# A change to a kernel

A Trainium2 kernel in raw Bass. Each change is traced through the code before it is run; then its result is given, and at the end why.

## The inputs

From the reference program:

~~~python
D_MODEL = 2048
BATCH = 1
SEQ = 256
DEPTH = 2
N_A_LAYERS = DEPTH // 2
N_B_LAYERS = DEPTH - N_A_LAYERS
S5_WIDTH = D_MODEL
S5_GROUP = 16
S5_GROUPS = S5_WIDTH // S5_GROUP
S5_STATE = 64
DT_MIN = 1e-3
DT_MAX = 1e-1
FOX_HEAD_DIM = 128
FOX_HEADS = D_MODEL // FOX_HEAD_DIM
FOX_WIDTH = FOX_HEADS * FOX_HEAD_DIM
Q_BLOCK = 128
RMS_EPS = 1e-6
NEG_INF = -1e30
F32 = jnp.float32
CHUNK = 64
EPS = 1e-6
NEG_INF_2 = -1e30
ROPE_BASE = 10000.0
RET_HEADS = 8
RET_DK = 128
RET_DV = 256
RET_QK_W = RET_HEADS * RET_DK
RET_V_W = RET_HEADS * RET_DV
MLA_HEADS = 16
MLA_Q_RANK = 512
MLA_KV_RANK = 512
MLA_NOPE = 128
MLA_ROPE = 64
MLA_DV = 128
MLA_V_W = MLA_HEADS * MLA_DV
N_BRANCH = 2
IN_SPLITS = (RET_QK_W, RET_QK_W, RET_V_W, RET_V_W, MLA_Q_RANK, MLA_KV_RANK, MLA_ROPE, MLA_V_W, N_BRANCH * D_MODEL)
D_IN = 2 * RET_QK_W + 2 * RET_V_W + MLA_Q_RANK + MLA_KV_RANK + MLA_ROPE + MLA_V_W + N_BRANCH * D_MODEL
_drawn_inputs = setup_inputs
def setup_inputs(seed=0):
    out = dict(first_inputs(seed))
    for name, value in second_inputs(seed + 1).items():
        if name != "x":
            out[name + "_2"] = value
    return out
def setup_inputs(seed=0):
    import zlib
    import numpy as np
    out = dict(_drawn_inputs(seed))
    spreads = {}
    factors = {'s5_a_re': 8.0,
     's5_b_glu': 8.0,
     'kv_norm': 3.648,
     'b_mod_2': 8.0,
     'g_norm_2': 8.0,
     'g_cq_2': 8.0,
     'g_ckv_2': 8.0,
     'w_uq_2': 5.787,
     'g_final_2': 2.82}
    for name, (base, spread) in spreads.items():
        noise = np.random.default_rng([zlib.crc32(name.encode()), seed]).standard_normal(out[name].shape)
        drawn = base * np.exp(spread * noise) if base else spread * noise
        out[name] = __import__('jax').numpy.asarray(drawn.astype(out[name].dtype))
    for name, factor in factors.items():
        out[name] = (out[name] * factor).astype(out[name].dtype)
    return out
~~~

## The kernel

This version passes the check below. Parts that the changes do not touch are left out, as marked.

~~~python
from contextlib import ExitStack
import math
import numpy as np
import concourse.bass as bass
from concourse import mybir
F32 = mybir.dt.float32
F32R = mybir.dt.float32r
I32 = mybir.dt.int32
ALU = mybir.AluOpType
ACT = mybir.ActivationFunctionType
AXX = mybir.AxisListType.X
P = 128
T = 256
D = 2048
KT = D // P
EPS = 1e-6
NEG = -1e30
GC, NS = 16, 64
PAIRS = D // GC // 2
CH = 4
NCH = T // CH
SG = 4
# ... lines 23 to 57 left out
for _l in range(2):
    VEC_AT[f"b_mod{_l}"] = KT * len(VECS) + 48 * _l
    VEC_AT[f"g_cq{_l}"] = KT * len(VECS) + 96 + 8 * _l
    VEC_AT[f"g_ckv{_l}"] = KT * len(VECS) + 96 + 8 * _l + 4
NVEC = KT * len(VECS) + 112
MAGIC = 1.5 * 2.0 ** 23
PI = float(np.float32(3.1415925))
TWO_PI_1 = 6.28125
# ... lines 66 to 72 stand in the diff
         [(f"{n}{l}", g) for l in range(2) for n, g in
          (("pre_l", 4), ("cq", 1), ("ckv", 1), ("mlagated", 4), ("retgated", 4), ("merged", 4))]
def running(pairs):
# ... lines 76 to 82 left out
SPLIT_BEFORE = running(SPLITS)
# ... lines 84 to 88 left out
def hybrid_program(nc, x_t, x_p, wstream, modstream, vecs, s5_adt, s5_b, s5_c, s5_cbd, s5_skip, fox_bf, positions,
                   eye, rope_inv, rope_swap, masks, decay, out):
    K = 1024
    BASE, TOP = 16512, 229344
    with ExitStack() as ctx:
        used = [BASE]
        def at(name, shape, dt, off):
            assert off + 4 * int(np.prod(shape[1:])) <= TOP, (name, off)
            return nc.alloc_sbuf_tensor_at(name, shape, dt, offset=off)
        def take(nbytes):
            o = used[0]
# ... lines 100 to 110 stand in the diff
        whi = [at(f"whi{i}", [P, BW], F32R, o_hi + i * 8 * K) for i in range(SPL)]
        wlo = [at(f"wlo{i}", [P, BW], F32R, o_lo + i * 8 * K) for i in range(SPL)]
        modw = [at(f"modw{i}", [P, MODW], F32, o_mod + i * 4 * K) for i in range(2)]
        modacc = at("modacc", [P, MODW], F32, o_macc)
        w1, w2, w3 = (at(f"w{i + 1}", [P, KT, T], F32, o_w[i]) for i in range(3))
        stg = at("stg", [P, 2, 4, T], F32, o_stg)
        ident = at("ident", [P, P], F32, take(512))
        part = at("part", [P, P], F32, take(512))
        ones_1 = at("ones_1", [P, 1], F32, take(32))
# ... lines 120 to 126 stand in the diff
        gsc = at("gsc", [P, KT], F32, take(64))
# ... lines 128 to 134 stand in the diff
        sm = [at(f"sm{i}", [P, PAIRS], F32, o_w[2] + K + i * 256) for i in range(12)]
        s5c = at("s5c", [P, 16, PAIRS], F32, o_trig)
        s5braw = [at(f"s5braw{i}", [P, 2, PAIRS // SG, GC], F32, o_w[2] + 12 * K + i * 2 * K) for i in range(2)]
        cbd = at("cbd", [P, 2, PAIRS // SG, 2 * GC], F32, o_w[2] + 28 * K)
# ... lines 139 to 155 stand in the diff
        smx = at("smx", [P, 2, 384], F32, o_stg)
        ptx = at("ptx", [P, 2, 384], F32, o_stg + 3 * K)
        vtx = at("vtx", [P, 2, T], F32, o_stg + 6 * K)
        rvt = at("rvt", [P, 2, 2, T], F32, o_stg + 3 * K)
        cqr = at("cqr", [P, 4, T], F32, o_cr)
        ckr = at("ckr", [P, 4, T], F32, o_cr + 4 * K)
        cqs = at("cqs", [P, 4, 2, T], F32R, o_h)
        cks = at("cks", [P, 4, 2, T], F32R, o_h + 8 * K)
        qkv_b = at("qkv_b", [P, 12, T], F32, o_cr)
        stg_tiles = at("stg_tiles", [P, 8, T], F32, o_stg)
        zsig = at("zsig", [P, 4, T], F32, o_cr + 6 * K)
        angs = [at(f"angs{i}", [P, T], F32, o_stg + i * K) for i in range(4)]
# ... lines 168 to 174 stand in the diff
            if name not in sems:
                sems[name] = ctx.enter_context(nc.semaphore(name))
            return sems[name]
# ... lines 178 to 196 left out
        def group(buf):
            return lambda g: buf[:, 4 * g:4 * g + 4, :]
        def vcol(name):
            return lambda i: vec[:, VEC_AT[name] + i:VEC_AT[name] + i + 1]
        def stg_half(g):
            return stg[:, g % 2, :, :]
# ... lines 203 to 208 left out
            def link(ins):
                n[0] += 1
                ins.then_inc(s, 1)
                eng.wait_ge(s, n[0])
# ... lines 213 to 241 left out
        def pieces(key, j):
# ... lines 243 to 245 left out
            first, last = key[1][:2] == "uq" and j == 0, key[1][:3] == "ukv" and j == nb - 1
# ... lines 247 to 251 left out
        def by_pair(first, ps, each):
            ap = s5c[:, first:first + 2, ps] if each else s5c[:, first:first + 1, ps]
            n = ps.stop - ps.start
            return ap.rearrange("p r (m c) -> p r m c", c=1).to_broadcast([P, 2, n, GC])
        def twice(ap):
# ... lines 257 to 264 stand in the diff
        def _(sp):
            sp.dma_start(adt[:, :, :], s5_adt).then_inc(sem("adt_loaded"), 16)
            for g in range(4):
                sp.dma_start(h[:, 4 * g:4 * g + 4, :], x_p[:, 4 * g:4 * g + 4, :]).then_inc(x_loaded[g], 16)
            for dst, src in ((vec[:, :], vecs), (ident[:, :], eye), (swaps[:, :, :], rope_swap), (invf[:, :], rope_inv),
                             (bfv[:, :], fox_bf)):
                sp.dma_start(dst, src).then_inc(params_loaded, 16)
            for n in range(2):
                sp.dma_start(raw[n][:, :], wstream[n]).then_inc(raw_loaded[n], 16)
            sp.dma_start(skipd[:, :, :], s5_skip).then_inc(sem("skip_loaded"), 16)
# ... lines 275 to 289 left out
            sp.dma_start(out, w1[:, :, :]).then_inc(sem("result_stored"), 16)
            sp.wait_ge(sem("result_stored"), 16)
        @block.gpsimd
# ... lines 293 to 299 stand in the diff
                if g + 1 < SG:
                    pool.wait_ge(sem("s5_w0"), g)
                    pool.dma_start(s5braw[(g + 1) % 2][:, :, :, :], s5_b[:, :, group_pairs(g + 1), :]
                                   ).then_inc(sem(f"b_again{g - 1}"), 16)
                pool.wait_ge(sem("k_done"), 4 * g)
# ... lines 305 to 311 stand in the diff
                pool.dma_start(modw[s][:, :], src).then_inc(mod_loaded[s], 16)
            for c in range(len(MOD_JOBS)):
                if c == 0:
# ... lines 315 to 321 left out
        def _(act):
            link = linked(act, "act_step")
            def split_hi(n, s):
                slot = s % RAW
                act.wait_ge(raw_loaded[slot], n * 4 + (16 - 4 * slot))
                act.activation(whi[s % SPL][:, :], raw[slot][:, :], ACT.Copy).then_inc(w_hi_done, 1)
# ... lines 328 to 333 left out
            def project(key, side=None):
                b0 = JOBS[key][0]
                def one(j, s):
                    piece, whole = pieces(key, j)
                    for t, par, _, q in tiles_of(key, j, s):
# ... lines 339 to 344 left out
                        if positive(j, t - 1):
                            act.wait_ge(acc_summed, t - 1)
                        act.activation(acctmp[:, par % 2, :], acc[par % 2][:, T:2 * T], ACT.Copy).then_inc(acc_low_copied, 1)
# ... lines 348 to 354 left out
                    act.wait_ge(sem("v_ready"), CH)
# ... lines 356 to 371 left out
            def split_x(name, src, dst, tiles):
                if tiles:
                    act.wait_ge(acc_done, tiles)
                for g in range(SPLIT_GROUPS[name]):
                    if name in STAGED_BEFORE:
                        act.wait_ge(x_staged, STAGED_BEFORE[name] + g + 1)
                    act.activation(dst[:, 4 * g:4 * g + 4, 0, :], src(g), ACT.Copy).then_inc(x_hi_done, 1)
# ... lines 379 to 382 left out
            def attend_slot(a0, k, heads):
                if k + 1 < heads:
                    i, a = k + 1, a0 + k + 1
                    act.wait_ge(sem("att_max"), a + 1)
                    for n, (lo, hi) in enumerate(((0, 128), (128, 384))):
                        last = act.activation(smx[:, i % 2, lo:hi], smx[:, i % 2, lo:hi], ACT.Exp,
                                              bias=stat[:, i % 2, 2 + n:3 + n], accum_out=stat[:, i % 2, 4 + n:5 + n])
                    last.then_inc(sem("att_exp"), 1)
                if 0 <= k - 1 < heads:
# ... lines 392 to 396 left out
                    act.activation(vtx[:, i % 2, :], bank[3][:, 0:256], ACT.Copy).then_inc(sem("att_copied"), 1)
# ... lines 398 to 404 left out
            for g in range(4):
                act.wait_ge(x_loaded[g], 16)
                act.activation(group(w1)(g), group(h)(g), ACT.Square).then_inc(sem("pre0_square"), 1)
            act.wait_ge(params_loaded, 80)
            act.wait_ge(sem("pre0_square"), 4)
            for k in range(KT):
                last = act.activation(h[:, k, :], h[:, k, :], ACT.Copy, scale=vcol("norm_pre0")(k))
                if k % 4 == 3:
                    last.then_inc(sem("x_scaled"), 1)
            root("pre0")
            split_hi(0, 0)
            split_x("pre0", stg_half, xs, 0)
# ... lines 417 to 425 stand in the diff
                    act.wait_ge(sem("y_done"), 2 * g + b + 1)
                    k = 4 * g + 2 * b
                    act.activation(w1[:, k:k + 2, :], bank[4 + b][:, :].rearrange("p (a t) -> p a t", a=2), ACT.Copy
                                   ).then_inc(sem("y_copied"), 1)
            def take_b(g, i):
                d, r = divmod(i, 2)
                act.wait_ge(sem("b_turned"), 8 * g + i + 1)
                src = bank[4 + i % 2][:, :].rearrange("p (k n) -> p k n", k=4)
                for m in range(2):
                    last = act.activation(bt[:, d, r, :, 64 * m:64 * m + 64], src[:, :, 64 * m:64 * m + 64], ACT.Copy,
                                          scale=half_mask(m))
                last.then_inc(sem("bt_ready"), 1)
            def take_k(g):
                act.wait_ge(sem("k_done"), 4 * (g + 1))
                src = bank[2][:, :].rearrange("p (d k c) -> p d k c", d=CH, k=4)
                for m in range(2):
                    c = slice(GC * m, GC * m + GC)
                    last = act.activation(kc[:, g, :, :, c], src[:, :, :, c], ACT.Copy, scale=half_mask(m))
                last.then_inc(sem("k_copied"), 1)
            def spread_k(g):
# ... lines 446 to 448 left out
                else:
                    act.wait_ge(sem("k_copied"), SG)
                for j in range(4):
                    rows = slice(32 * j, 32 * j + 32)
                    last = act.activation(k128[rows, :, :, rows], kc[rows, g, :, :, :], ACT.Copy)
                last.then_inc(sem("k_spread"), 1)
            def keep_states(b):
# ... lines 456 to 462 stand in the diff
                if i == 0 and g:
                    take_e(g - 1)
# ... lines 465 to 469 left out
            def z_side(j):
                if j == 0:
                    take_e(SG - 1)
                if 1 <= j <= SG:
# ... lines 474 to 520 stand in the diff
                for i in range(4 * g, 4 * g + 4):
                    last = act.activation(w3[:, i, :], w3[:, i, :], ACT.Sigmoid, bias=vcol("b_glu")(i))
                last.then_inc(sem("glu_gate"), 1)
            def glu_side(j):
                if j < 4:
                    if j >= 2:
                        act.wait_ge(sem("z_used"), j - 1)
                    act.activation(stg_half(j), group(w2)(j), ACT.Sigmoid).then_inc(sem("z_gate"), 1)
# ... lines 529 to 535 left out
            for g in range(4):
# ... lines 537 to 539 left out
                act.activation(stg_half(g), group(h)(g), ACT.Square).then_inc(sq_done, 1)
# ... lines 541 to 543 left out
            act.wait_ge(x_lo_done, SPLIT_BEFORE["kv"] + 4)
# ... lines 545 to 554 left out
            def forget(j):
                if j == 0:
                    act.wait_ge(sem("forget_in"), 1)
                    link(act.activation(fcum[0:FOX_H, 1, :], fcum[0:FOX_H, 0, :], ACT.Abs))
                    act.activation(fcum[0:FOX_H, 1, :], fcum[0:FOX_H, 1, :], ACT.Exp, scale=-1.0).then_inc(sem("forget_exp"), 1)
# ... lines 560 to 691 left out
        def _(dve):
# ... lines 693 to 750 left out
            def split_x(name, src, dst, g):
                dve.wait_ge(x_hi_done, SPLIT_BEFORE[name] + g + 1)
                dve.tensor_tensor(out=dst[:, 4 * g:4 * g + 4, 1, :], in0=src(g), in1=dst[:, 4 * g:4 * g + 4, 0, :].bitcast(F32),
                                  op=ALU.subtract).then_inc(x_lo_done, 1)
# ... lines 755 to 794 left out
            def tt(out_, a, b, op):
                return dve.tensor_tensor(out=out_, in0=a, in1=b, op=op)
# ... lines 797 to 861 left out
            for g in range(5):
                if g < 4:
                    dve.wait_ge(sem("x_scaled"), g + 1)
                    if g >= 2:
                        dve.wait_ge(x_lo_done, SPLIT_BEFORE["pre0"] + g - 1)
                    tt(stg_half(g), group(h)(g), bcast(rstd[:, :], 4), ALU.mult).then_inc(x_staged, 1)
# ... lines 868 to 873 left out
            def first_power(g):
# ... lines 875 to 879 left out
                else:
                    dve.wait_ge(x_lo_done, SPLIT_BEFORE["pre0"] + 4)
# ... lines 882 to 884 left out
            def next_power(g, d):
                ps = group_pairs(g)
                if d == 1 and g:
                    dve.wait_ge(sem("k_done"), 4 * g)
# ... lines 889 to 896 left out
            def carry_constants():
# ... lines 898 to 904 left out
                link(tt(S[5], S[0], S[2], ALU.mult))
                tt(C[7], S[3], S[4], ALU.subtract)
# ... lines 907 to 925 stand in the diff
                if j == 8:
                    output_power(1)
                if i == 1:
                    next_power(g, 2)
                if i == 2:
                    next_power(g, 3)
                    if g + 1 < SG:
                        first_power(g + 1)
# ... lines 934 to 959 stand in the diff
                tt(hcross, cross, prev[:, ::-1, :], ALU.mult).then_inc(scanned, 1)
# ... lines 961 to 1023 stand in the diff
                tt(group(w1)(g), group(w1)(g), group(w3)(g), ALU.mult).then_inc(x_staged, 1)
            def glu_side(j):
# ... lines 1026 to 1033 stand in the diff
                    glu_mul(j // 4 - 1)
            project((None, "glu"), lambda j: tile(w3, j), side=glu_side)
            glu_mul(3)
# ... lines 1037 to 1039 left out
            project((None, "s5out"), lambda j: tile(w3, j).rearrange("p (c s) -> p s c", s=CH),
                    turn=lambda ap: ap.rearrange("p (s c) -> p s c", s=CH))
# ... lines 1042 to 1062 left out
            def forget(j):
                if j == 0:
                    dve.tensor_scalar(F[0], krope[0:FOX_H, :], bfv[:, :], None, ALU.add).then_inc(sem("forget_in"), 1)
                    dve.wait_ge(sem("forget_exp"), 1)
                    dve.tensor_scalar(F[1], F[1], 1.0, None, ALU.add).then_inc(sem("forget_1p"), 1)
# ... lines 1068 to 1234 left out
        def _(pe):
# ... lines 1236 to 1328 left out
            def kernels(g, d):
# ... lines 1330 to 1336 left out
                for k in range(4):
                    for r in range(2):
                        for j in range(4):
                            at_k = (4 * d + k) * 2 * GC
                            mm = pe.matmul(bank[2][32 * j:32 * j + 32, at_k:at_k + 2 * GC],
                                           wgen[d % 2][:, r, 4 * k + j, :, :].rearrange("q a c -> q (a c)"),
                                           cbd[:, r, 4 * k + j, :], start=(r == 0), stop=(r == 1 and d > 0),
                                           skip_group_check=True)
                            if k == 3 and r == 1 and 0 < d:
                                mm.then_inc(sem("k_done") if d == CH - 1 else sem("k_half"), 1)
                    if d == 0:
                        for j in range(4):
                            mm = pe.matmul(bank[2][32 * j:32 * j + 32, at_k:at_k + 2 * GC], ident[:, 32 * j:32 * j + 32],
# ... lines 1350 to 1352 left out
            def ends(g):
                pe.wait_ge(acc_summed, 4 * g + 4)
                pe.wait_ge(sem("bt_ready"), 8 * (g + 1))
                pe.wait_ge(sem("k_copied"), g + 1)
                for k in range(4):
                    for r in range(2):
                        at_k = (2 * k + r) * NCH
                        for s in range(CH):
                            for j in range(4):
                                rows = slice(32 * j, 32 * j + 32)
                                mm = pe.matmul(bank[j][:, at_k:at_k + NCH], bt[rows, CH - 1 - s, r, k, :],
                                               w1[rows, 4 * g + k, s * NCH:(s + 1) * NCH], start=(s == 0), stop=(s == CH - 1))
                                if k == 3 and r == 1 and s == CH - 1:
                                    mm.then_inc(sem("e_done"), 1)
            def within(g):
                pe.wait_ge(sem("k_spread"), g + 1)
                pe.wait_ge(sem("y_copied"), 2 * g)
                for k in range(4):
                    at_k = k % 2 * T
                    for d in range(CH):
                        mm = pe.matmul(bank[4 + k // 2][:, at_k + NCH * d:at_k + T], k128[:, d, k, :], w1[:, 4 * g + k, 0:T - NCH * d],
                                       start=(d == 0), stop=(d == CH - 1), skip_group_check=True)
                    if k % 2:
                        mm.then_inc(sem("y_done"), 1)
            def u_side(j):
# ... lines 1378 to 1380 left out
                if j == 0:
                    pe.wait_ge(params_loaded, 80)
# ... lines 1383 to 1389 left out
            def z_side(j):
                if j == 0:
                    ends(SG - 1)
# ... lines 1393 to 1428 stand in the diff
            pe.wait_ge(ms_ready, NORM_NO["post0"] + 1)
            rms("mid", stg_half)
            project((None, "k"), xs, fresh="kv")
# ... lines 1432 to 1436 left out
            def fox_scores(i, b):
                sel = ident[:, i:i + 1]
                for n, (lo, m) in enumerate(((0, P), (P, T))):
# ... lines 1440 to 1442 left out
                    mm = pe.matmul(o, sel.to_broadcast([P, P]), fcum[:, 4, 0:m], start=False, stop=True)
# ... lines 1444 to 1453 left out
            for l in range(2):
# ... lines 1455 to 1459 left out
                def rope_side(j):
                    if j % 2:
                        u = j // 2
                        if u == 0:
                            pe.wait_ge(acc_summed, JOBS[(l, "rv")][1])
# ... lines 1465 to 1468 left out
                def ret_score(i):
# ... lines 1470 to 1477 left out
                    for m in range(2):
                        for e in range(2):
                            mm = pe.transpose(bank[2 + i % 2][:, m * T + e * P:m * T + (e + 1) * P],
# ... lines 1481 to 1507 left out
                def norm_side(j):
# ... lines 1509 to 1517 left out
                    for a in range(2):
                        for e in range(2):
                            mm = pe.matmul(b[:, a * T:(a + 1) * T], part[:, :], src[:, 2 * a + e, :],
# ... lines 1521 to 1526 left out
                def mg_side(j):
                    if j == 1:
                        rms(f"ckv{l}", lambda g: stg_half(0))
                    if j == 2:
                        pe.wait_ge(acc_summed, JOBS[(l, "mg")][1])
# ... lines 1532 to 1534 left out
                def mla_scores(i, b):
                    g, m = divmod(i, HG)
                    if m == 0:
                        pe.wait_ge(acc_summed, JOBS[(l, f"ukv{g}")][1] + 8)
                        pe.wait_ge(rope_done, ROPE_L * l + 11 + 2 * g)
                    half = slice(64 * (m % 2), 64 * (m % 2) + 64)
                    for n, (lo, w) in enumerate(((0, P), (P, T))):
                        o = b[:, lo:lo + w]
                        pe.matmul(o, head_tile(g, m)[:, n * P:(n + 1) * P], head_tile(g, 6 + m)[:, 0:w], start=True, stop=False)
                        mm = pe.matmul(o, head_tile(g, 4 + m // 2)[half, n * P:(n + 1) * P], krope[half, 0:w], start=False, stop=True)
                    return mm
                mla_slot = lambda k: attend_slot(a0, k, MLA_H, mla_scores, lambda i: head_tile(i // HG, 10 + i % HG))
                for g in range(MLA_G):
                    project((l, f"uq{g}"), cqs, fresh=f"cq{l}" if g == 0 else None, kts=4)
                    def q_rope(j):
                        if j == 0:
                            pe.wait_ge(acc_summed, JOBS[(l, f"uq{g}")][1] + 6)
# ... lines 1552 to 1564 left out
                sum_tile(nxt, KT - 1)
        engines.close()
_INS = ["x_t", "x_p", "wstream", "modstream", "vecs", "s5_adt", "s5_b", "s5_c", "s5_cbd", "s5_skip", "fox_bf", "positions",
# ... lines 1568 to 1577 stand in the diff
        inv[:, j] = f[p % (dim // 2)]
    out["rope_inv"] = inv
    swap = np.zeros((P, 2, P), np.float32)
    for j, dim in enumerate((128, 64)):
# ... lines 1582 to 1612 left out
def lay_out(x, norm_pre, norm_post, s5_w_in, s5_a_re, s5_a_im, s5_log_dt, s5_b_re, s5_b_im, s5_c_re, s5_c_im, s5_d,
# ... lines 1614 to 1619 left out
    parts = {"norm_pre0": norm_pre[0], "norm_pre1": norm_pre[1], "norm_post0": norm_post[0], "norm_post1": norm_post[1],
# ... lines 1621 to 1676 left out
~~~

## The check

Each version is built for the chip and then run in the instruction-level simulator with its race detector on. The run must end, and the outputs must be finite and agree with the reference within bounds. A version can fail by a data race, a semaphore race, a deadlock, NaN or inf, wrong values, a read of memory that it has not written, or a refusal by the build. The simulator fills memory that was never written with NaN and refuses most reads of bytes that still belong to an earlier tile. The race detector takes semaphore waits and drains, with what follows from them, as order. Queue order serves between TensorE's matmuls and transposes, except in the row-tile case below; on another engine it does not order a compute instruction's write after an earlier compute instruction's read, whatever the distance. It also counts as data races, when nothing orders them, two engines on one PSUM bank and 32-partition quadrant, reads included; two matmuls from different row tiles of one tiling mode into one bank and quadrant; and two Pool instructions in which different Q7 cores both read or both write the same 16 partitions, the cores being counted from each operand's start partition. A wait on an engine's compute instruction covers its earlier compute instructions. Most reads of SBUF or PSUM bytes last written under another tensor's name are refused, padding included.

## Change 1, to the kernel above

~~~diff
--- before.py
+++ after.py
@@ -66,7 +66,6 @@
 TWO_PI_2 = float(np.float32(2 * math.pi - TWO_PI_1).view(np.uint32) & np.uint32(0xFFFFF000)) and \
     float((np.float32(2 * math.pi - TWO_PI_1).view(np.uint32) & np.uint32(0xFFFFF000)).view(np.float32))
 TWO_PI_3 = float(np.float32(2 * math.pi - TWO_PI_1 - TWO_PI_2))
-GELU_IN, GELU_CUBE = math.sqrt(2 / math.pi), 0.044715
 NORMS = [("pre0", 1, D), ("post0", KT, D), ("mid", 4, D), ("post1", KT, D), ("pre_l0", 4, D), ("cq0", 1, 512), ("ckv0", 1, 512),
          ("pre_l1", KT, D), ("cq1", 1, 512), ("ckv1", 1, 512), ("final", KT, D)]
 SPLITS = [("pre0", 4), ("gelu", 4), ("s5gated", 4), ("kv", 4), ("pre1", 4), ("foxgated", 4)] + \
@@ -100,11 +99,11 @@
             used[0] += -(-nbytes // 32) * 32
             assert used[0] <= TOP, used[0]
             return o
-        o_h, o_xs = take(16 * K), take(32 * K)
+        o_h, o_mod, o_stg, o_macc = take(16 * K), take(8 * K), take(8 * K), take(4 * K)
+        o_tmp, o_xs = take(2 * K), take(32 * K)
         o_raw, o_hi, o_lo = take(RAW * 8 * K), take(SPL * 8 * K), take(SPL * 8 * K)
-        o_mod, o_macc = take(2 * 4 * K), take(4 * K)
         o_w = [take(16 * K) for _ in range(3)]
-        o_cr, o_stg = take(16 * K), take(8 * K)
+        o_cr = take(16 * K)
         h = at("h", [P, KT, T], F32, o_h)
         xs = at("xs", [P, KT, 2, T], F32R, o_xs)
         raw = [at(f"raw{i}", [P, BW], F32, o_raw + i * 8 * K) for i in range(RAW)]
@@ -120,7 +119,7 @@
         swaps = at("swaps", [P, 2, P], F32, take(1024))
         o_trig = take(4 * K)
         trig = at("trig", [P, 2, 2, T], F32, o_trig)
-        acctmp = at("acctmp", [P, 2, T], F32, take(2 * K))
+        acctmp = at("acctmp", [P, 2, T], F32, o_tmp)
         vec = at("vec", [P, NVEC], F32, take(4 * NVEC))
         modv = [at(f"modv{l}", [P, 48], F32, take(192)) for l in range(2)]
         cact = at("cact", [P, KT], F32, take(64))
@@ -128,7 +127,7 @@
         rstd = at("rstd", [P, T], F32, take(K))
         o_krope = take(K)
         krope = at("krope", [P, T], F32, o_krope)
-        invf = at("invf", [P, 4], F32, take(32))
+        invf = at("invf", [P, 6], F32, take(32))
         bfv = at("bfv", [FOX_H, 1], F32, take(32))
         stat = at("stat", [P, 2, 8], F32, take(64))
         adt = at("adt", [P, 3, PAIRS], F32, o_w[2])
@@ -139,17 +138,19 @@
         bt = at("bt", [P, CH, 2, 4, P], F32, o_w[1])
         wgen = [at(f"wgen{i}", [P, 2, PAIRS // SG, 2, GC], F32, o_stg + 4 * K * i) for i in range(2)]
         kc = at("kc", [P, SG, CH, 4, 2 * GC], F32, o_mod)
-        wtmp = at("wtmp", [P, 2, PAIRS // SG, GC], F32, o_mod + 8 * K)
-        skipd = at("skipd", [P, KT, 2 * GC], F32, o_mod + 10 * K)
+        wtmp = at("wtmp", [P, 2, PAIRS // SG, GC], F32, o_macc)
+        skipd = at("skipd", [P, KT, 2 * GC], F32, o_macc + 2 * K)
         k128 = at("k128", [P, CH, 4, P], F32, o_w[1] + 8 * K)
         state = at("state", [P, 2, PAIRS, NCH], F32, o_w[2])
-        ring = at("ring", [P, 8, 2, PAIRS], F32, o_mod + 8 * K)
+        ring = at("ring", [P, 12, 2, PAIRS], F32, o_macc)
         craw = at("craw", [P, 2, PAIRS, GC], F32, o_h + 8 * K)
-        vgen = [at(f"vgen{i}", [P, 2, PAIRS, GC], F32, o) for i, o in enumerate((o_h, o_h + 8 * K, o_mod, o_stg))]
+        vgen = [at(f"vgen{i}", [P, 2, PAIRS, GC], F32, o) for i, o in enumerate((o_h, o_h + 8 * K, o_stg, o_mod))]
+        vall = at("vall", [P, CH, 2, PAIRS, GC], F32, o_h)
+        step_in_slot = (0, 1, 3, 2)
         vtmp = [at(f"vtmp{i}", [P, PAIRS, GC], F32, o) for i, o in
-                enumerate((o_w[2] + 4 * K, o_w[2] + 8 * K, o_w[1] + 12 * K, o_w[1] + 12 * K))]
-        vedge = at("vedge", [P, CH, 2, 2 * GC], F32, o_krope)
-        gtmp = [at(f"gtmp{i}", [P, 4, T], F32, o) for i, o in enumerate((o_mod + 8 * K, o_trig))]
+                enumerate((o_w[2] + 4 * K, o_w[2] + 8 * K, o_w[2] + 12 * K, o_w[1] + 12 * K))]
+        shift = at("shift", [P, NCH], F32, o_krope)
+        ycs = [at(f"ycs{g}", [P, 4, CH, 4, 2, GC], F32, o_xs + (16 if g == 1 else 24) * K) for g in range(SG)]
         mask = at("mask", [P, 2, 384], F32, o_cr + 12 * K)
         dmat = at("dmat", [P, RET_H, 384], F32, o_cr)
         fcum = at("fcum", [P, 5, T], F32, o_cr)
@@ -168,7 +169,7 @@
         posi = at("posi", [P, T], I32, o_stg + 7 * K)
         acc = [ctx.enter_context(nc.psum_tensor(f"acc{i}", [P, 512], F32)) for i in range(2)]
         bank = [ctx.enter_context(nc.psum_tensor(f"bank{i}", [P, 512], F32)) for i in range(6)]
-        ybank = [[[bank[0], bank[1]], [bank[2], bank[3]]], [[bank[4], bank[5]], acc]]
+        ybank = [[bank[0], bank[1]], [bank[2], bank[3]]]
         away = {n: nc.dram_tensor(n, (P, KT, T), F32, kind="Internal").ap() for n in ("gated_retention", "ga_gate", "residual")}
         sems = {}
         def sem(name):
@@ -257,8 +258,14 @@
             return ap.rearrange("p r m (a c) -> p r m a c", a=1).to_broadcast([P, 2, PAIRS // SG, 2, GC])
         def half_mask(h, rows=slice(0, P)):
             return invf[rows, 2 + h:3 + h]
-        def later(ap):
-            return ap.rearrange("p (k c) -> p k c", c=NCH)[:, :, 1:NCH]
+        def row_mask(m):
+            return invf[:, 4 + m:5 + m]
+        scanned_by = (4, 12, 20, 28, 36, 37, 38, 39, 42, 45, 48, 51, 54, 57, 60, 62)
+        def steps_of(j):
+            return range(scanned_by[j - 1] + 1 if j else 1, scanned_by[j] + 1)
+        def kept_in(j):
+            kept = [0 if i <= 0 else scanned_by[i - 1] // 4 for i in (j - 1, j)]
+            return range(kept[0], kept[1])
         engines = ctx.enter_context(ExitStack())
         block = engines.enter_context(nc.Block())
         @block.sync
@@ -293,7 +300,6 @@
         def _(pool):
             pool.memset(part[:, :], 1.0 / 256).then_inc(sem("ones_set"), 1)
             pool.memset(ones_1[:, :], 1.0).then_inc(sem("ones_set"), 1)
-            pool.memset(vedge[:, :, :, :], 0.0).then_inc(sem("edge_zeroed"), 1)
             pool.wait_ge(x_lo_done, SPLIT_BEFORE["pre0"] + 4)
             pool.dma_start(craw[:, :, :, :], s5_c).then_inc(sem("c_loaded"), 16)
             for g in range(1, SG):
@@ -305,7 +311,7 @@
                 pool.dma_start(cbd[:, :, :, :], s5_cbd[g]).then_inc(sem("cbd_again"), 16)
             pool.wait_ge(sem("e_done"), 4 * SG)
             pool.memset(k128[:, :, :, :], 0.0).then_inc(sem("k_zeroed"), 1)
-            pool.wait_ge(sem("yi_done"), 8 * SG)
+            pool.wait_ge(sem("yc_done"), 2 * SG)
             pool.dma_start(h[:, :, :], x_t).then_inc(sem("x_back"), 16)
             def load(m, s):
                 src = modstream[m] if isinstance(m, int) else modstream[bass.ds(m, 1), :, :].rearrange("a p n -> (a p) n")
@@ -417,9 +423,11 @@
             split_hi(1, 1)
             def take_e(g):
                 act.wait_ge(sem("e_done"), 4 * (g + 1))
+                if g == SG - 1:
+                    act.wait_ge(sem("v_ready"), 3)
                 for j in range(4):
-                    act.activation(state[:, :, :, :].rearrange("p r (q k j) c -> p q j k r c", q=SG, j=4)[:, g, j, :, :, :],
-                                   bank[j][:, :].rearrange("p (k r c) -> p k r c", k=4, r=2), ACT.Copy
+                    act.activation(state[:, :, :, 0:NCH - 1].rearrange("p r (q k j) c -> p q j k r c", q=SG, j=4)[:, g, j, :, :, :],
+                                   bank[j][:, :].rearrange("p (k r c) -> p k r c", k=4, r=2)[:, :, :, 0:NCH - 1], ACT.Copy
                                    ).then_inc(sem("e_copied"), 1)
             def take_y(g):
                 for b in range(2):
@@ -456,7 +464,7 @@
                 n = min(4, NCH - 2 - 4 * b)
                 act.wait_ge(sem("s5_scanned"), 4 * (4 * b + n))
                 act.activation(state[:, :, :, 4 * b + 1:4 * b + 1 + n],
-                               ring[:, 4 * (b % 2):4 * (b % 2) + n, :, :].rearrange("p n r m -> p r m n"), ACT.Copy
+                               ring[:, 4 * (b % 3):4 * (b % 3) + n, :, :].rearrange("p n r m -> p r m n"), ACT.Copy
                                ).then_inc(sem("states_kept"), 1)
             def u_side(j):
                 g, i = divmod(j, 4)
@@ -474,47 +482,44 @@
                     take_y(j - 1)
                 if j < SG:
                     spread_k(j)
-                if j:
-                    keep_states(j - 1)
+                for b in kept_in(j):
+                    keep_states(b)
                 if j == 8:
                     act.activation(cact[:, :], vec[:, VEC_AT["c"]:VEC_AT["c"] + KT], ACT.Sigmoid).then_inc(sem("c_sigmoid"), 1)
-                if j == 13:
-                    act.wait_ge(sem("edge_zeroed"), 1)
-                    for v in range(CH):
-                        act.activation(vedge[:, v, 0, GC:2 * GC], vgen[v][:, 0, 0, :], ACT.Copy)
-                        last = act.activation(vedge[:, v, 1, 0:GC], vgen[v][:, 1, PAIRS - 1, :], ACT.Copy)
-                    last.then_inc(sem("edges_ready"), 1)
                 if j == 14:
                     act.wait_ge(sem("ones_set"), 2)
-                    act.activation(stat[:, 0, 0:1], ones_1[:, :], ACT.Tanh)
+                    act.activation(stat[:, 0, 0:1], ones_1[:, :], ACT.Gelu_apprx_tanh)
             project((None, "z"), side=z_side)
             keep_states(15)
-            def gelu_square(g):
-                act.wait_ge(sem("y_full"), g + 1)
+            def take_yc(g):
+                act.wait_ge(sem("yc_done"), 2 * (g + 1))
                 if g >= 2:
-                    act.wait_ge(sem("gelu_done"), g - 1)
-                act.activation(gtmp[g % 2][:, :, :], group(w1)(g), ACT.Square, scale=math.sqrt(GELU_CUBE)
-                               ).then_inc(sem("gelu_squared"), 1)
-            def gelu_tanh(g):
-                act.wait_ge(sem("gelu_arg"), g + 1)
-                act.activation(gtmp[g % 2][:, :, :], gtmp[g % 2][:, :, :], ACT.Tanh, scale=GELU_IN).then_inc(sem("gelu_tanh"), 1)
+                    act.wait_ge(sem("y_turned"), 4 * g - 6)
+                for b in range(2):
+                    last = act.activation(
+                        ycs[g][:, 2 * b:2 * b + 2, :, :, 0, :].rearrange("p t s j c -> p (t s j) c"),
+                        ybank[g % 2][b][:, :].rearrange("p (n c) -> p n c", c=GC), ACT.Copy, scale=row_mask(0))
+                last.then_inc(sem("yc_even"), 1)
+            def gelu(g):
+                act.wait_ge(sem("y_added"), 2 * (g + 1))
+                act.activation(group(w1)(g), group(w1)(g), ACT.Gelu_apprx_tanh).then_inc(sem("gelu_done"), 1)
             def gelu_hi(g):
                 act.wait_ge(sem("gelu_done"), g + 1)
-                act.activation(xs[:, 4 * g:4 * g + 4, 0, :], group(w1)(g), ACT.Copy, scale=0.5).then_inc(x_hi_done, 1)
+                act.activation(xs[:, 4 * g:4 * g + 4, 0, :], group(w1)(g), ACT.Copy).then_inc(x_hi_done, 1)
             act.wait_ge(acc_done, 32)
-            gelu_square(0)
-            gelu_square(1)
-            gelu_tanh(0)
-            gelu_square(2)
-            gelu_tanh(1)
+            take_yc(0)
+            take_yc(1)
+            gelu(0)
+            take_yc(2)
             gelu_hi(0)
-            gelu_square(3)
-            gelu_tanh(2)
+            gelu(1)
+            take_yc(3)
             gelu_hi(1)
-            gelu_tanh(3)
+            gelu(2)
             gelu_hi(2)
+            gelu(3)
             gelu_hi(3)
-            act.wait_ge(sem("yi_done"), 8 * SG)
+            act.wait_ge(sem("yc_done"), 2 * SG)
             act.dma_start(mask[:, :, :], masks).then_inc(sem("masks_loaded"), 16)
             def glu_gate(g):
                 act.wait_ge(acc_summed, JOBS[(None, "glu")][1] + 4 * g + 4)
@@ -907,19 +912,31 @@
                 link(dve.tensor_scalar(C[8], S[5], 2.0, None, ALU.mult))
                 link(dve.tensor_scalar(C[9], C[8], -1.0, None, ALU.mult))
             every = slice(0, PAIRS)
-            def output_power(v):
+            def output_power(v, parts=range(3)):
                 src, out_, tmp = (vgen[v - 1] if v else craw), vgen[v], vtmp[v][:, :, :]
                 turn = by_pair(5, every, True)[:, 0, :, :]
-                tt(out_[:, :, :, :], src[:, :, :, :], by_pair(4, every, False), ALU.mult)
-                link(tt(tmp, src[:, 1, :, :], turn, ALU.mult))
-                link(tt(out_[:, 0, :, :], out_[:, 0, :, :], tmp, ALU.subtract))
-                link(tt(tmp, src[:, 0, :, :], turn, ALU.mult))
-                tt(out_[:, 1, :, :], out_[:, 1, :, :], tmp, ALU.add).then_inc(sem("v_ready"), 1)
-                dve.wait_ge(sem("v_ready"), v + 1)
+                for part in parts:
+                    if part == 0:
+                        tt(out_[:, :, :, :], src[:, :, :, :], by_pair(4, every, False), ALU.mult).then_inc(sem("v_scaled"), 1)
+                    if part == 1:
+                        link(tt(tmp, src[:, 1, :, :], turn, ALU.mult))
+                        dve.wait_ge(sem("v_scaled"), v + 1)
+                        link(tt(out_[:, 0, :, :], out_[:, 0, :, :], tmp, ALU.subtract))
+                    if part == 2:
+                        link(tt(tmp, src[:, 0, :, :], turn, ALU.mult))
+                        tt(out_[:, 1, :, :], out_[:, 1, :, :], tmp, ALU.add).then_inc(sem("v_ready"), 1)
+                        dve.wait_ge(sem("v_ready"), v + 1)
             def u_side(j):
                 g, i = divmod(j, 4)
                 if j == 0:
                     carry_constants()
+                    dve.wait_ge(params_loaded, 80)
+                    dve.memset(shift[:, 0:1], 0.0).then_inc(sem("shift_set"), 1)
+                    tt(shift[:, 1:NCH], ident[:, 0:NCH - 1], ident[:, NCH:2 * NCH - 1], ALU.add).then_inc(sem("shift_set"), 1)
+                if j == 15:
+                    dve.wait_ge(sem("k_done"), 4 * SG)
+                    output_power(2)
+                    dve.memset(state[:, :, :, NCH - 1:NCH], 0.0).then_inc(sem("state_end_zeroed"), 1)
                 if j == 4:
                     dve.wait_ge(sem("c_loaded"), 16)
                     output_power(0)
@@ -934,26 +951,13 @@
                 if i == 3 and g + 1 < SG:
                     next_power(g + 1, 1)
             project((None, "u"), lambda j: tile(w1, j), side=u_side)
-            same, cross = s5c[:, 8:10, :], s5c[:, 10:12, :]
-            hsame, hcross = s5c[:, 12:14, :], s5c[:, 14:16, :]
-            scanned = sem("s5_scanned")
-            def scan_step(c):
-                prev, now, n0 = state[:, c - 1, :, :], state[:, c, :, :], 4 * (c - 1)
-                if n0:
-                    dve.wait_ge(scanned, n0)
-                tt(hsame, same, prev, ALU.mult).then_inc(scanned, 1)
-                tt(hcross, cross, prev[:, ::-1, :], ALU.mult).then_inc(scanned, 1)
-                dve.wait_ge(scanned, n0 + 1)
-                tt(hsame, hsame, now, ALU.add).then_inc(scanned, 1)
-                dve.wait_ge(scanned, n0 + 3)
-                tt(now, hsame, hcross, ALU.add).then_inc(scanned, 1)
             same = s5c[:, 7:8, :].to_broadcast([P, 2, PAIRS])
             cross = s5c[:, 8:10, :]
             hsame, hcross = s5c[:, 10:12, :], s5c[:, 12:14, :]
             scanned = sem("s5_scanned")
             def scan_step(c):
                 n0 = 4 * (c - 1)
-                prev = ring[:, (c - 2) % 8, :, :] if c > 1 else state[:, :, :, 0]
+                prev = ring[:, (c - 2) % 12, :, :] if c > 1 else state[:, :, :, 0]
                 if n0:
                     dve.wait_ge(scanned, n0)
                 tt(hsame, same, prev, ALU.mult).then_inc(scanned, 1)
@@ -961,63 +965,49 @@
                 dve.wait_ge(scanned, n0 + 1)
                 tt(hsame, hsame, state[:, :, :, c], ALU.add).then_inc(scanned, 1)
                 dve.wait_ge(scanned, n0 + 3)
-                tt(ring[:, (c - 1) % 8, :, :], hsame, hcross, ALU.add).then_inc(scanned, 1)
+                tt(ring[:, (c - 1) % 12, :, :], hsame, hcross, ALU.add).then_inc(scanned, 1)
             def z_side(j):
                 if j == 0:
                     dve.wait_ge(sem("e_copied"), 4 * SG)
-                if j >= 2:
-                    dve.wait_ge(sem("states_kept"), j - 1)
-                for c in range(4 * j + 1, min(4 * j + 5, NCH - 1)):
+                for c in steps_of(j):
+                    if c % 4 == 1 and c > 12:
+                        dve.wait_ge(sem("states_kept"), c // 4 - 2)
                     scan_step(c)
-                if j == 6:
+                if j == 5:
                     dve.wait_ge(sem("k_spread"), SG)
                     dve.wait_ge(sem("y_done"), 2 * SG)
-                    output_power(2)
-                if j == 9:
-                    output_power(3)
+                if j in (5, 6, 7):
+                    output_power(3, (j - 5,))
             project((None, "z"), None, side=z_side)
             dve.wait_ge(sem("c_sigmoid"), 1)
             tt(cact[:, :], cact[:, :], vec[:, VEC_AT["c"]:VEC_AT["c"] + KT], ALU.mult).then_inc(sem("cact_ready"), 1)
+            def take_yc(g):
+                dve.wait_ge(sem("yc_done"), 2 * (g + 1))
+                if g >= 2:
+                    dve.wait_ge(sem("y_turned"), 4 * g - 6)
+                for b in range(2):
+                    last = dve.tensor_scalar(
+                        ycs[g][:, 2 * b:2 * b + 2, :, :, 1, :].rearrange("p t s j c -> p (t s j) c"),
+                        ybank[g % 2][b][:, :].rearrange("p (n c) -> p n c", c=GC), row_mask(1), None, ALU.mult)
+                last.then_inc(sem("yc_odd"), 1)
             def y_add(g):
-                dve.wait_ge(sem("yi_done"), 8 * (g + 1))
                 for b in range(2):
-                    k = 4 * g + 2 * b
-                    y = later(w1[:, k:k + 2, :].rearrange("p a t -> p (a t)"))
-                    for m in range(2):
-                        part_ = later(ybank[g % 2][m][b][:, :])
-                        last = dve.scalar_tensor_tensor(out=y, in0=part_, scalar=half_mask(m), in1=y, op0=ALU.mult, op1=ALU.add)
-                        if m == 0:
-                            link(last)
-                last.then_inc(sem("y_full"), 1)
-            def gelu_arg(g):
-                dve.wait_ge(sem("gelu_squared"), g + 1)
-                dve.scalar_tensor_tensor(out=gtmp[g % 2][:, :, :], in0=gtmp[g % 2][:, :, :], scalar=1.0, in1=group(w1)(g),
-                                         op0=ALU.add, op1=ALU.mult).then_inc(sem("gelu_arg"), 1)
-            def gelu_twice(g):
-                dve.wait_ge(sem("gelu_tanh"), g + 1)
-                dve.scalar_tensor_tensor(out=group(w1)(g), in0=gtmp[g % 2][:, :, :], scalar=1.0, in1=group(w1)(g),
-                                         op0=ALU.add, op1=ALU.mult).then_inc(sem("gelu_done"), 1)
-            def gelu_lo(g):
-                dve.wait_ge(x_hi_done, SPLIT_BEFORE["gelu"] + g + 1)
-                dve.scalar_tensor_tensor(out=xs[:, 4 * g:4 * g + 4, 1, :], in0=group(w1)(g), scalar=0.5,
-                                         in1=xs[:, 4 * g:4 * g + 4, 0, :].bitcast(F32), op0=ALU.mult, op1=ALU.subtract
-                                         ).then_inc(x_lo_done, 1)
+                    dve.wait_ge(sem("y_turned"), 2 * g + b + 1)
+                    y = w1[:, 4 * g + 2 * b:4 * g + 2 * b + 2, :]
+                    tt(y, y, bank[4 + b][:, :].rearrange("p (a t) -> p a t", a=2), ALU.add).then_inc(sem("y_added"), 1)
+            dve.wait_ge(sem("y_copied"), 2 * SG)
+            take_yc(0)
+            take_yc(1)
             y_add(0)
+            take_yc(2)
             y_add(1)
-            gelu_arg(0)
+            split_x("gelu", group(w1), xs, 0)
+            take_yc(3)
             y_add(2)
-            gelu_arg(1)
-            gelu_twice(0)
+            split_x("gelu", group(w1), xs, 1)
             y_add(3)
-            gelu_arg(2)
-            gelu_twice(1)
-            gelu_lo(0)
-            gelu_arg(3)
-            gelu_twice(2)
-            gelu_lo(1)
-            gelu_twice(3)
-            gelu_lo(2)
-            gelu_lo(3)
+            split_x("gelu", group(w1), xs, 2)
+            split_x("gelu", group(w1), xs, 3)
             dve.wait_ge(sem("cact_ready"), 1)
             def glu_mul(g):
                 dve.wait_ge(sem("glu_gate"), g + 1)
@@ -1026,8 +1016,7 @@
                 if j < 4:
                     dve.wait_ge(sem("z_gate"), j + 1)
                     link(tt(stg_half(j), stg_half(j), group(w2)(j), ALU.mult))
-                    dve.scalar_tensor_tensor(out=group(w1)(j), in0=group(w1)(j), scalar=0.5, in1=stg_half(j),
-                                             op0=ALU.mult, op1=ALU.mult).then_inc(sem("z_used"), 1)
+                    tt(group(w1)(j), group(w1)(j), stg_half(j), ALU.mult).then_inc(sem("z_used"), 1)
                 if j == 4:
                     dve.wait_ge(sem("z_used"), 4)
                 if j in (5, 9, 13):
@@ -1393,36 +1382,47 @@
                 if 1 <= j <= SG:
                     within(j - 1)
             project((None, "z"), xs, side=z_side)
-            def spread(s, r, p, m):
-                if (r, p, m) == (0, 0, 1):
-                    return vedge[64:P, s, 0, :]
-                if (r, p, m) == (1, PAIRS - 1, 0):
-                    return vedge[0:64, s, 1, :]
-                at_p = (r * PAIRS + p - m) * GC
-                return vgen[s][64 * m:64 * m + 64, :, :, :].rearrange("q r p c -> q (r p c)")[:, at_p:at_p + 2 * GC]
-            def across(g):
+            def carried(g):
                 if g >= 2:
-                    pe.wait_ge(sem("y_full"), g - 1)
+                    pe.wait_ge(sem("yc_even"), g - 1)
+                    pe.wait_ge(sem("yc_odd"), g - 1)
                 for k in range(4):
-                    for s in range(CH):
-                        at_k = (k % 2 * CH + s) * NCH
+                    dst = ybank[g % 2][k // 2][:, :].rearrange("q (t s j c) -> q t s j c", t=2, s=CH, j=4)[:, k % 2]
+                    for j in range(4):
+                        p = 16 * g + 4 * k + j
                         for r in range(2):
-                            for j in range(4):
-                                for m in range(2):
-                                    rows = slice(64 * m, 64 * m + 64)
-                                    p = 16 * g + 4 * k + j
-                                    mm = pe.matmul(ybank[g % 2][m][k // 2][32 * j:32 * j + 32, at_k + 1:at_k + NCH],
-                                                   spread(s, r, p, m), state[rows, r, p, 0:NCH - 1],
-                                                   start=(r == 0), stop=(r == 1))
-                                    if k == 3 and s == CH - 1 and r == 1:
-                                        mm.then_inc(sem("yi_done"), 1)
-            pe.wait_ge(acc_summed, 32)
+                            for m in range(2):
+                                rows = slice(64 * m, 64 * m + 64)
+                                mm = pe.matmul(dst[rows, :, j, :], state[rows, r, p, :], vall[rows, :, r, p, :],
+                                               start=(r == 0), stop=(r == 1), skip_group_check=True)
+                                if k == 3 and j == 3 and r == 1:
+                                    mm.then_inc(sem("yc_done"), 1)
+            def turn_y(g):
+                pe.wait_ge(sem("yc_even"), g + 1)
+                pe.wait_ge(sem("yc_odd"), g + 1)
+                for b in range(2):
+                    if g:
+                        pe.wait_ge(sem("y_added"), 2 * g + b - 1)
+                    for t in range(2):
+                        for i in range(CH):
+                            at_s = t * T + step_in_slot[i] * NCH
+                            mm = pe.matmul(bank[4 + b][:, at_s:at_s + NCH],
+                                           ycs[g][:, 2 * b + t, i, :, :, :].rearrange("q j m c -> q (j m c)"), shift[:, :],
+                                           start=True, stop=True, skip_group_check=True)
+                    mm.then_inc(sem("y_turned"), 1)
             pe.wait_ge(sem("y_copied"), 2 * SG)
             pe.wait_ge(sem("v_ready"), CH)
-            pe.wait_ge(sem("edges_ready"), 1)
+            pe.wait_ge(sem("shift_set"), 2)
+            pe.wait_ge(sem("state_end_zeroed"), 1)
             pe.wait_ge(sem("states_kept"), 16)
-            for g in range(SG):
-                across(g)
+            carried(0)
+            carried(1)
+            turn_y(0)
+            carried(2)
+            turn_y(1)
+            carried(3)
+            turn_y(2)
+            turn_y(3)
             project((None, "glu"), xs, fresh="gelu")
             project((None, "s5out"), xs, fresh="s5gated", side=sum_side("post0"))
             sum_tile("post0", KT - 1)
@@ -1568,10 +1568,11 @@
         "eye", "rope_inv", "rope_swap", "masks", "decay"]
 def shape_constants():
     out = {"eye": np.eye(P, dtype=np.float32)}
-    inv = np.zeros((P, 4), np.float32)
+    inv = np.zeros((P, 6), np.float32)
     p = np.arange(P)
     for m in range(2):
         inv[:, 2 + m] = p % 32 // 16 == m
+        inv[:, 4 + m] = p // 64 == m
     for j, dim in enumerate((128, 64)):
         ex = (np.arange(0, dim, 2, dtype=np.float32) / np.float32(dim)).astype(np.float32)
         f = (np.float32(1.0) / np.power(np.float32(10000.0), ex, dtype=np.float32)).astype(np.float32)
~~~

### Trace

1. Hunks in order.
- GELU constants go.
- Allocation order becomes o_h, o_mod, o_stg, o_macc, o_tmp, o_xs; `acctmp` sits at o_tmp; `invf` is [P, 6].
- `wtmp`, `skipd` and `ring` (12 slots) move to o_macc; `vgen[2]` to o_stg, `vgen[3]` to o_mod; new `vall` at o_h, `shift`, `ycs` inside o_xs; `vtmp[2]` moves to o_w[2]+12K.
- `ybank` becomes bank0..3; new `row_mask`, `steps_of`, `kept_in`.
- Pool: the `vedge` memset goes; the `h` reload waits on `yc_done`.
- ACT: `take_e` waits on `v_ready`, copies 63 columns; new `take_yc`, `gelu` with `Gelu_apprx_tanh`.
- DVE: `output_power` in parts, `v_scaled`, `shift`, state memset, scan schedule, `take_yc`, `y_add`.
- PE: `carried` and `turn_y` replace `across`; the `acc_summed >= 32` wait goes.

2. Space. The old takes were 16+32+8+4+48+16+8+2 = 134K beside raw/hi/lo; the new ones are 16+8+8+4+2+32+48+16 = 134K. `invf` needs 24 bytes of its 32. `ring` is 12·2·64·4 = 6144 bytes from o_macc, so it covers all 2K of `acctmp`. The old `ring` was 4K at o_mod+8K, which was o_macc exactly.

3. Is `acctmp` live while ring slots 8..11 are used? A slot is 512 bytes, so slot 8 starts at o_macc+4096 = o_tmp. Step c = 9 writes slot 8, in z side j = 1. ACT's `project` holds `act.activation(acctmp[:, par % 2, :], acc[par % 2][:, T:2 * T], ACT.Copy)`. DVE calls `project((None, "z"), None, side=z_side)` with no destination, and ACT waits on `acc_done` 32, which points to another path for z. The deciding lines (339 to 344, 693 to 750) are left out, so this stays open.

4. `vall` layout. Shape [P, 4, 2, 64, 16] fp32 is 32K from o_h: slot 0 at o_h, slot 1 at o_h+8K, slot 2 at o_h+16K = o_mod, slot 3 at o_h+24K = o_stg. So slot 2 holds `vgen[3]` and slot 3 holds `vgen[2]`, matching `step_in_slot = (0, 1, 3, 2)`. The addresses agree.

5. Who writes those bytes under the name `vall` before the first read? The name appears in its declaration, `at("vall", ...)`, a tensor of its own, and in `pe.matmul(dst[rows, :, j, :], state[rows, r, p, :], vall[rows, :, r, p, :], ...)`. The bytes are written by `output_power`: `out_ = vgen[v]`, tensors named `vgen0` to `vgen3`, last by `tt(out_[:, 1, :, :], out_[:, 1, :, :], tmp, ALU.add).then_inc(sem("v_ready"), 1)`. PE waits `v_ready >= CH` = 4 before `carried(0)`, so all four writes are complete. The first matmul (g = k = j = r = m = 0) reads `vall[0:64, :, 0, 0, :]`: 64 bytes each at o_h, o_h+8K, o_mod, o_stg. The diff introduces the name, and no added line writes it. The check refuses most reads of bytes last written under another tensor's name, and this matmul's read is one of such bytes on every schedule.

6. Earlier DVE changes in u side. j = 0: `shift[:, 0:1]` memset and `shift[:, 1:64] = ident[:, 0:63] + ident[:, 64:127]`, disjoint columns, after `params_loaded` 80; `shift_set` reaches 2. `output_power` v = 0 at j = 4: `v_scaled` becomes 1, waited at `v + 1` before the in-place subtract; each `link` orders the reuse of `tmp`. j = 15: `output_power(2)` writes o_stg over `wgen`, after `k_done >= 16`, the last read of `wgen` by `kernels`. The `v_ready` order is v = 0, 1, 2, 3, which the waits `v + 1` match.

7. `vtmp[2]` at o_w[2]+12K covers both `s5braw` (12K to 16K) and lies inside `state` (32K from o_w[2]). Against `state`: `take_e(g)` writes pairs 16g..16g+15, r = 0 at bytes 4096g.. of `state`; 12K..16K is g = 3, r = 0. The new `act.wait_ge(sem("v_ready"), 3)` at g == 3 orders that copy after `output_power(2)`. Against `s5braw`: the readers are in left-out lines, with `k_done >= 16` waited before the write.

8. State memset: `state[:, :, :, 63:64]` at j = 15 touches one word per 256 bytes across 32K, including `cbd` (o_w[2]+28K, read by `kernels`, covered by `k_done` 16) and `vtmp[2]`, whose last read is covered by `dve.wait_ge(v_ready, 3)`. `take_e` now writes columns 0..62 only, disjoint from 63. PE waits on `state_end_zeroed`.

9. Scan schedule. `steps_of(0)` = 1..4, (1) = 5..12, (4) = 29..36, (15) = 61..62. Step c overwrites slot (c−1)%12. c = 13 reuses slot 0 and waits `states_kept >= 13//4 − 2 = 1`, batch 0. c = 61 waits for 13, batch 12, slots 0..3. `kept_in(1)` = {0}, (2) = {1, 2}, (3) = {3, 4}, (15) = {14} since 57//4 = 14 and 60//4 = 15; `keep_states(15)` follows with n = 2 and wait 248 = 4·62. Batch 0 is kept in ACT side 1 and needed in DVE side 2, so no cycle forms over batch 0. Total 16, as PE waits.

10. `output_power(3)` at z j = 5, 6, 7 writes o_mod (`kc`) after `k_spread >= 4` and `vtmp[3]` inside `k128` after `y_done >= 8`. It reads `vgen[2]` under its own name.

11. PSUM in `carried`. m = 0 uses rows and output partitions 0..63, m = 1 uses 64..127: different row tiles, different quadrants. The Trainium skill, "PSUM — Partial Sum Buffer", says `first_mm` clears bits, not data, over bank × quadrants; each group's r = 0 and r = 1 are adjacent for its quadrants, so no open group is cleared. `yc_done` gains 2 per g, matching `2 * (g + 1)`.

12. After `carried(0)`: ACT `take_yc(0)` and DVE `take_yc(0)` both wait only on `yc_done >= 2` and both read all of `ybank[0][b][:, :]`. Nothing orders the two reads. Two engines on one bank and quadrant, reads included, count as a data race; the same page measured ScalarE and VectorE reads colliding. This fault is real, but both reads follow the completion of `carried(0)`.

13. `ycs[0]` at o_xs+24K is written after `acc_done` 32 on ACT. `gelu_hi(0)` writes xs bytes 0..8K, `gelu_hi(2)` 16K..24K after `y_added` 6, beyond `turn_y(1)`. `turn_y` waits `y_added >= 2g + b − 1` for bank reuse. Whether `Gelu_apprx_tanh` is the enum's spelling is not printed; the Trainium skill, "ScalarE: Activation LUTs", names such a function.

14. Ranking. The `vall` read in the first matmul of `carried(0)` is certain and precedes the PSUM read pair of step 12, which needs `yc_done`. The `ring`/`acctmp` overlap of step 3 would come earlier but is not shown by printed lines. The forecast is a refused read of bytes written as `vgen0`..`vgen3`, with the bank conflict next in line.

Verdict before the run: it reads memory that it has not written, or goes out of bounds (chance of passing: 3 in 100).

### Result

The version read memory that it had not written, or went out of bounds.

~~~text
RuntimeError: Attempt to read data for sbuf tensor vall_113 (id: 70) accessed memory that's potentially conflicting with
  - vgen0_109 (line 96, 
~~~

## Trying a fix

Step 5 found it: `vall_113` is the tensor the matmul reads, `vgen0_109` the one that wrote; the message is cut after line 96. A repair needs one name, so `vgen` becomes views of `vall`. Step 12's unordered bank reads, next in line, are mended by `yc_even`.

~~~diff
--- before.py
+++ after.py
@@ -145,7 +145,7 @@
         ring = at("ring", [P, 12, 2, PAIRS], F32, o_macc)
         craw = at("craw", [P, 2, PAIRS, GC], F32, o_h + 8 * K)
-        vgen = [at(f"vgen{i}", [P, 2, PAIRS, GC], F32, o) for i, o in enumerate((o_h, o_h + 8 * K, o_stg, o_mod))]
         vall = at("vall", [P, CH, 2, PAIRS, GC], F32, o_h)
         step_in_slot = (0, 1, 3, 2)
+        vgen = [vall[:, s, :, :, :] for s in step_in_slot]
         vtmp = [at(f"vtmp{i}", [P, PAIRS, GC], F32, o) for i, o in
                 enumerate((o_w[2] + 4 * K, o_w[2] + 8 * K, o_w[2] + 12 * K, o_w[1] + 12 * K))]
@@ -983,5 +983,5 @@
             tt(cact[:, :], cact[:, :], vec[:, VEC_AT["c"]:VEC_AT["c"] + KT], ALU.mult).then_inc(sem("cact_ready"), 1)
             def take_yc(g):
-                dve.wait_ge(sem("yc_done"), 2 * (g + 1))
+                dve.wait_ge(sem("yc_even"), g + 1)
                 if g >= 2:
                     dve.wait_ge(sem("y_turned"), 4 * g - 6)
~~~

The four views keep the old addresses, with powers 2 and 3 in slots 3 and 2, so writes and reads share the name `vall`. DVE now reads each `ybank` after ACT has finished it; ACT's wait on `yc_done` carries the matmuls' order over. ACT's `take_yc(3)` needs only `y_added` 4, which DVE gives first, so no cycle forms. Space is unchanged. The `ring` and `acctmp` overlap, resting on left-out lines, remains the main risk. Chance of passing: 72 in 100.

The patched version passed the check.

The run confirms the shared name together with the new order; neither hunk was tested alone, and nothing ran on a chip. The views cure the refused read without moving data. The `yc_even` wait orders DVE's `ybank` reads behind ACT's on the same pair of banks; reads of different pairs may still overlap. The forecast's "needs only `y_added` 4" is false: `take_yc(3)` itself waits for `yc_done` 8 and `y_turned` 6, though no cycle follows.

## Why change 1 failed

The deciding rule is the check's: most reads of bytes last written under another tensor's name are refused, this matmul's among them, even at agreeing addresses. Before the change `vgen` tensors also lay over other tensors, but `spread` read them as `vgen[s]`, the name that wrote them. Only the checker objects to the name: the `v_ready` wait orders the writes before the read, so a chip would read the intended bytes here (not run).

The trace in hindsight. Steps 4 and 5 decided the case and hold. Step 3 rested on left-out lines; the patched version keeps `ring` at 12 slots over `acctmp` and passes, so that overlap does not fail the check. Step 7's `s5braw` readers, also left out, are settled the same way, and step 13's doubt on `Gelu_apprx_tanh` went with the build. Step 12's pair of reads was never reported by a run: the first run stopped at the refused read, and the patched version orders the two. By the check's rule on one bank and quadrant they were a race, and the Trainium skill, "PSUM — Partial Sum Buffer", reports such paired ScalarE and VectorE reads raising a collision error on trn2.

To carry over. When a change reads bytes through a tensor placed by offset over other tensors, on any engine, find the last writer of each byte before the read and check that it writes under the name that is read; if it does not, the checker refuses most such reads even though addresses and waits are right.
